# A change to a kernel

A Trainium2 kernel in raw Bass. Each change is traced through the code before it is run; then its result is given, and at the end why.

## The inputs

From the reference program:

~~~python
D_MODEL = 1024
BATCH = 1
SEQ = 1024
DEPTH = 1
DEC_BATCH = 8
DEC_SEQ = 4
PAST_LEN = 8192
PAGE_SIZE = 128
N_META = 16
CHUNK = 64
EPS = 1e-6
SSM_EXPAND = 2
D_INNER = SSM_EXPAND * D_MODEL
SSM_HEAD_DIM = 64
SSM_HEADS = D_INNER // SSM_HEAD_DIM
SSM_GROUPS = 4
SSM_STATE = 128
SSM_CONV = 4
SSM_XBC = D_INNER + 2 * SSM_GROUPS * SSM_STATE
GDN_HEADS = 8
GDN_DK = 128
GDN_DV = 128
GDN_CONV = 4
GDN_QKV = GDN_HEADS * (2 * GDN_DK + GDN_DV)
D_FF = 2816
FFN_CONV = 3
IN_SIZES = (D_INNER, SSM_XBC, SSM_HEADS, GDN_QKV, GDN_HEADS, GDN_HEADS, GDN_HEADS * GDN_DV, D_MODEL, D_MODEL)
IN_DIM = sum(IN_SIZES)
kernel_name = "hybrid_ssd_gdn_convffn_meta_step"
~~~

The reference program's inputs, by name, type and shape:

~~~text
x_prompt: float32 [1, 1024, 1024]
x_sample: float32 [8, 4, 1024]
state_ssm: float32 [1, 8, 32, 64, 128]
state_ssm_conv: float32 [1, 8, 3, 3072]
state_gdn: float32 [1, 8, 8, 128, 128]
state_gdn_conv: float32 [1, 8, 3, 3072]
state_ffn_conv: float32 [1, 8, 2, 2816]
meta_tokens: float32 [16, 1024]
norm_mix_w: float32 [1, 1024]
w_in: float32 [1, 1024, 11312]
ssm_conv_w: float32 [1, 4, 3072]
ssm_conv_b: float32 [1, 3072]
ssm_dt_bias: float32 [1, 32]
ssm_a_log: float32 [1, 32]
ssm_d: float32 [1, 32]
ssm_norm_w: float32 [1, 2048]
gdn_conv_w: float32 [1, 4, 3072]
gdn_dt_bias: float32 [1, 8]
gdn_a_log: float32 [1, 8]
gdn_norm_w: float32 [1, 128]
w_ssm_out: float32 [1, 2048, 1024]
w_gdn_out: float32 [1, 1024, 1024]
w_o: float32 [1, 1024, 1024]
norm_ffn_w: float32 [1, 1024]
w_up: float32 [1, 1024, 5632]
ffn_conv_w: float32 [1, 3, 2816]
ffn_conv_b: float32 [1, 2816]
w_down: float32 [1, 2816, 1024]
norm_f_w: float32 [1024]
~~~

## The kernel

This version passes the check below. Parts that the changes do not touch are left out, as marked.

~~~python
from contextlib import ExitStack, contextmanager
import numpy as np
import concourse.bass as bass
from concourse import mybir
ALU = mybir.AluOpType
ACT = mybir.ActivationFunctionType
AX = mybir.AxisListType.X
F32 = mybir.dt.float32
F32R = mybir.dt.float32r
BF16 = mybir.dt.bfloat16
P = 128
DM = 1024
KD = DM // P
META, SEQ, NB, NT = 16, 1024, 8, 4
TP = META + SEQ
TS = NB * NT
T = TP + TS
C = 104
# ... lines 19 to 21 left out
HG = 8
H = HS + HG
DI = HS * PS
XT, GT = 24, 24
ZT, OT = 16, 8
NTILE = XT + GT + ZT + OT + 16
NSCAN = XT + GT + ZT + OT
W4 = 4
FF, FT, W3 = 2816, 22, 3
EPS = 1e-6
# ... lines 32 to 41 left out
        self.sem, self.per = nc.alloc_semaphore(name), per
    def at(self, rnd, k=None):
        return self.per * rnd + (self.per if k is None else k) + 1
    def ahead(self, rnd):
        return self.per * rnd + 1
class Loads:
    def __init__(self, nc, name, places, dmas=1, primed=0):
        self.sems = [nc.alloc_semaphore(f"{name}{i}") for i in range(places)]
        self.dmas, self.primed = dmas, primed
    def prime(self, eng):
        for s in self.sems:
            eng.sem_inc(s, self.primed)
    def at(self, rnd):
        return 16 * self.dmas * (rnd + 1) + self.primed
    def ahead(self, rnd):
        return 16 * self.dmas * rnd + self.primed
def prime(eng, *events):
    for e in events:
        eng.sem_inc(e.sem, 1)
# ... lines 61 to 72 left out
def norm_phase(nc, tag, x, w_in, ones, hi=None, lo=None, out=None, x_in=None, con=None, masks=None):
    with phase(nc) as ctx:
        sb = allocator(ctx, nc)
        CN = NCOL[0][1]
        sq, v = sb(f"{tag}_sq", [P, 2, KD, CN]), sb(f"{tag}_v", [P, 2, KD, CN])
        w, eps, lnv, rstd = (sb(f"{tag}_{n}", s) for n, s in (("w", [P, KD]), ("eps", [P, 1]), ("ln", [P, 3, CN]),
# ... lines 79 to 85 left out
        eps_set, squared, folded, summed, ln_done, rstd_done, scaled, hi_done, lo_done = (
# ... lines 87 to 114 left out
        def _(act):
# ... lines 116 to 125 left out
            act.wait_ge(eps_set.sem, eps_set.at(0))
            for n, (c0, cn) in enumerate(NCOL):
# ... lines 128 to 130 left out
                act.activation(lnv[:, n, 0:cn], ps[:, n, 0:cn], ACT.Ln, bias=eps[:, 0:1], scale=1.0 / DM).then_inc(ln_done.sem, 1)
# ... lines 132 to 139 left out
        def _(dve):
            prime(dve, eps_set, folded, scaled, lo_done)
            dve.memset(eps[:, :], EPS).then_inc(eps_set.sem, 1)
# ... lines 143 to 191 left out
def gates_phase(nc, d, hi, lo, tab, con, sums):
    NCH = NC + 1
    with phase(nc) as ctx:
# ... lines 195 to 254 left out
        def _(act):
# ... lines 256 to 270 left out
            act.activation(tab["E"][0:C, :, :], acc[0:C, :, :], ACT.Exp).then_inc(ev["decays_done"].sem, 1)
# ... lines 272 to 282 left out
        def _(dve):
# ... lines 284 to 289 left out
            dve.memset(raw[:, :, :], 0.0).then_inc(ev["zeroed"].sem, 1)
# ... lines 291 to 293 left out
            dve.wait_ge(ev["zeroed"].sem, ev["zeroed"].at(0, 1))
# ... lines 295 to 339 left out
            dve.scalar_tensor_tensor(out=tab["nBE"][0:C, :, :], in0=tab["beta"][0:C, :, :], scalar=-1.0,
                                     in1=tab["E"][0:C, :, HS:H], op0=ALU.mult, op1=ALU.mult).then_inc(ev["be_done"].sem, 1)
# ... lines 342 to 345 left out
def project_phase(nc, d, hi, lo, scratch, sums, first, sel):
    CT = XT + GT
    UW, UP = 3 + TP + 7 * NB, TP + 7 * NB
    with phase(nc) as ctx:
# ... lines 350 to 359 left out
        consts_in = Loads(nc, "p_consts_in", 1, 3)
# ... lines 361 to 381 left out
        def _(sp):
# ... lines 383 to 385 left out
            sp.dma_start(cw[:, :, :], d["conv_w"]).then_inc(consts_in.sems[0], 16)
            sp.dma_start(cb[:, :], d["conv_b"]).then_inc(consts_in.sems[0], 16)
            sp.dma_start(old[:, :, :], d["conv_old"]).then_inc(consts_in.sems[0], 16)
            def store(m, u, i, kind):
# ... lines 390 to 394 left out
                sp.dma_start(scratch[bass.ds(m, 1)].rearrange("a p n -> p a n"), O[:, u:u + 1, :]).then_inc(stored.sems[u], 16)
            def body(m, u, i, kind):
                if not isinstance(m, int):
                    sp.wait_ge(lo_done[u].sem, lo_done[u].at(i))
                    sp.dma_start(w[:, u:u + 1, :, :],
                                         d["w_in"][bass.ds(m + 2, 1)].rearrange("a p k n -> p a k n")).then_inc(w_in.sems[u], 16)
                store(m, u, i, kind)
            def load_first(kind):
                if kind == "sigmoid":
                    for u in range(2):
                        sp.wait_ge(stored.sems[u], stored.at(NSCAN // 2 - 1))
                    sp.dma_start(sel[3 * H:3 * H + 3, :, :], sums[:, 0:C].rearrange("(a h) n -> a h n", a=3)).then_inc(
                        first_in.sems[0], 16)
                    sp.dma_start(first[:, :, :], scratch[0:NSCAN, :, 0:C].rearrange("m p n -> p m n")).then_inc(
# ... lines 409 to 474 left out
        def _(dve):
# ... lines 476 to 480 left out
            dve.wait_ge(consts_in.sems[0], consts_in.at(0))
# ... lines 482 to 486 left out
            def body(m, u, i, kind):
# ... lines 488 to 494 left out
                dve.tensor_scalar(Y[:, u, 0, 0:UP], U[:, u, 0:UP], cw[:, bass.ds(m, 1), 0:1],
                                            cb[:, bass.ds(m, 1)], ALU.mult, ALU.add).then_inc(tap[u].sem, 1)
# ... lines 497 to 504 left out
        def _(pool):
            prime(pool, *old_put, *new_got)
            pool.wait_ge(consts_in.sems[0], consts_in.at(0))
            with pool.Fori(0, CT // 2) as i:
                for u in range(2):
                    pool.wait_ge(tap[u].sem, tap[u].ahead(i))
                    pool.tensor_copy(
                        seqs(U[:, u, :])[:, :, 0:3],
                        old[:, bass.ds(2 * i + u, 1), :].rearrange("p a (b t) -> p (a b) t", t=3)).then_inc(old_put[u].sem, 1)
                    pool.wait_ge(evacuated[u].sem, evacuated[u].at(i))
                    pool.tensor_copy(new[:, bass.ds(2 * i + u, 1), 0:3], U[:, u:u + 1, TP:TP + 3]).then_inc(new_got[u].sem, 1)
                    pool.tensor_copy(
                        new[:, bass.ds(2 * i + u, 1), 3:27].rearrange("p a (b t) -> p (a b) t", t=3),
                        seqs(U[:, u, :])[:, :, 4:7]).then_inc(new_got[u].sem, 1)
EARLY = (XT - G) * 4 * TS + (NSCAN - XT + G) * TS
def early_views(early):
    flat = early[:, :, :].rearrange("p m n -> p (m n)")
    n = (XT - G) * 4 * TS
    return (flat[:, 0:n].rearrange("p (m a i) -> p m a i", a=4, i=TS),
            flat[:, n:EARLY].rearrange("p (m i) -> p m i", i=TS))
def scan_phase(nc, d, tab, con, scratch, mixed, sums, chunk0):
# ... lines 526 to 530 left out
    XG, ZG = HPG * PS, NHB * P
    tag = "scan"
    with phase(nc) as ctx:
# ... lines 534 to 536 left out
        sel = [con["selT"], buf("sel", [P, H, C], BF16)]
        cd = [chunk0, buf("chunk1", [P, NSCAN, c])]
# ... lines 539 to 543 left out
        CW = P
        D, X, TL = buf("D", [P, 2, 2, HG // 2, CW]), buf("X", [P, HG // 2, CW]), buf("TL", [P, HG // 2, CW])
        mat = buf("mat", [P, 2, HG // 2, c])
        ss, rs, lg, be = buf("ss", [P, 3, HG]), buf("rs", [P, 2, 2, HG]), buf("lg", [P, 3, HG]), buf("os", [P, 5, HG])
        ors, eps = buf("ors", [P, HG]), buf("eps", [P, 1])
# ... lines 549 to 554 left out
        S = buf("S", [P, 1, HG, P])
# ... lines 556 to 559 left out
        def both(which, pair, l, m=c):
            w = 1 << l
            n = CW if w > 16 else c // (2 * w) * 2 * w
            t = D[0:m, which, 0, pair, 0:CW]
            step = HG // 2 * CW
            return bass.AP(tensor=t.tensor, offset=t.offset, ap=[list(t.ap[0]), [2 * w, n // (2 * w)], [step + w, 2], [1, w]])
        def both_half(which, hb):
            t = D[0:c, which, 0, 2 * hb, 0:CW]
# ... lines 568 to 576 left out
            return c - (1 << l) if 2 << l > c else c // 2
        A, B, E_ = (0, 1), (2, 3), (4, 5, 6, 7)
        PAIR = B + A
        def upper(hb):
            return dec[0:c, hb, :, :].rearrange("p (x y) i -> p x y i", y=2)[:, 0::2, :, :]
        def halves(ap):
            return ap.rearrange("p (x y) i -> p x y i", y=2)
# ... lines 584 to 597 stand in the diff
        m_segL, a_decL, a_id, a_R = E("m_segL"), E("a_decL"), E("a_id"), E("a_R", 4 * (nl - 1))
        v_C, v_D1, v_D2 = E("v_C", 2), E("v_D1", 2), E("v_D2", 2)
        m_KS, m_VN, m_QS, m_AV, m_SU, m_oT = (E("m_KS", 2), E("m_VN", 2), E("m_QS", 2), E("m_AV", 2),
                                              E("m_SU", 2), E("m_oT", 2))
        m_x, m_B, m_CB, m_sseg, m_in, m_inter, m_h, m_z, m_yT = (
            E("m_x", 4), E("m_B"), E("m_CB"), E("m_sseg", 8), E("m_in", 4), E("m_inter", 4), E("m_h", 4),
            E("m_z", 4), E("m_yT", 4))
        a_qsq, a_k, a_ksq, a_ln, a_rs, a_kT, a_kbT, a_dec = (
            E("a_qsq"), E("a_k", 2), E("a_ksq"), E("a_ln"), E("a_rs"), E("a_kT", 2), E("a_kbT", 2), E("a_dec", 2))
        a_X, a_vn, a_osq, a_oln, a_ors, a_on = (E("a_X", 4 * nl), E("a_vn", 2), E("a_osq"), E("a_oln"), E("a_ors"),
                                              E("a_on"))
        a_B, a_cb, a_sdec, a_ysq, a_yln, a_yrs, a_x, a_yn = (E("a_B"), E("a_cb"), E("a_sdec", 8), E("a_ysq", 4), E("a_yln"),
                                                        E("a_yrs"), E("a_x", 4), E("a_yn", 4))
        v_vb, v_ss, v_kn, v_kbn, v_AT, v_qk, v_T, v_TTn = (
            E("v_vb", 2), E("v_ss", 2), E("v_kn"), E("v_kbn"), E("v_AT", 2), E("v_qk", 2),
            E("v_T", 4 * nl), E("v_TTn", 4 * nl))
        v_res, v_o1, v_o2, v_S0, v_S1, v_oq, v_oss, v_yg = (
            E("v_res", HG), E("v_o1", 2), E("v_o2", 2), E("v_S0"), E("v_S1", 2), E("v_oq"), E("v_oss"),
            E("v_yg", 2))
        v_xdt, v_wg, v_y1, v_tmp, v_y2, v_h0, v_h1, v_yz, v_ys = (
            E("v_xdt", 4), E("v_wg", 8), E("v_y1", 4), E("v_tmp", 4), E("v_y2", 4), E("v_h0", 4),
            E("v_h1", 4), E("v_yz", 4), E("v_ys", 4))
        v_rq, v_oqs = E("v_rq"), E("v_oqs")
        p_y0 = E("p_y0", 4)
        p_kw, p_mat, p_wx = E("p_kw"), E("p_mat", 2 * levels), E("p_wx", 4)
# ... lines 623 to 630 left out
        def at(tile, t, n=c):
            return tab[tile][0:n, bass.ds(t, 1), :].rearrange("p a m -> p (a m)")
        def decay(t, lo_, hi_):
            return tab["EL"][:, bass.ds(t, 1), lo_:hi_]
        @block.sync
        def _(sp):
            sp.dma_start(drow[:, :], d["ssm_d"].to_broadcast([P, HS])).then_inc(consts_in.sems[0], 16)
            sp.dma_start(snw[:, :], d["ssm_norm"]).then_inc(consts_in.sems[0], 16)
            sp.dma_start(gnw[:, :], d["gdn_norm"]).then_inc(consts_in.sems[0], 16)
# ... lines 640 to 647 stand in the diff
                sp.dma_start(mixed[:, :, bass.ds(t * C, C)].rearrange("m p n -> p m n"),
# ... lines 649 to 660 stand in the diff
            sp.dma_start(sel[0][3 * H:3 * H + 3, :, 0:TS], sums[:, TP:T].rearrange("(a h) n -> a h n", a=3)).then_inc(
                next_in.sems[0], 16)
            sp.dma_start(rest, scratch[XT - G:NSCAN, :, TP:T].rearrange("m p n -> p m n")).then_inc(next_in.sems[0], 16)
            for a in range(4):
                sp.dma_start(rep[:, :, a, :], scratch[0:XT - G, :, TP:T].rearrange("m p n -> p m n")).then_inc(next_in.sems[0], 16)
            sp.wait_ge(v_S1.sem, v_S1.at(NC - 1))
            sp.wait_ge(v_h1.sem, v_h1.at(NC - 1))
            sp.dma_start(d["gdn_new"][0], S[:, 0, :, :].rearrange("p h v -> p (h v)")).then_inc(state_out.sems[0], 16)
# ... lines 669 to 676 left out
        def _(pe):
            prime(pe, m_sseg, m_inter, m_in, m_h, m_z, m_k, m_x, m_v, m_B, m_CB, m_qss, m_seg, m_segL, m_kT, m_kbT, m_G,
                  m_QK, m_T, m_X, m_dTT, m_KS, m_VN, m_QS, m_AV, m_SU, m_yT, m_oT)
            ident = con["ident"]
            def turn(place, bk, tile):
                for k in range(4):
                    ins = pe.transpose(ps[0:c, bk, k * P:(k + 1) * P], cd[place][:, tile + k, :], ident[:, :])
                return ins
            def k_in(u, r):
                pe.wait_ge(loaded.sems[u], 8 * (r - u) + 16)
# ... lines 687 to 696 left out
            def body(t, u, r, first, last):
                ch = cd[u]
                def decays(bk, heads, hidden):
                    out = ps[0:c, bk, 0:4 * c]
                    pe.matmul(out, tab["naccT"][0:3 * H + 3, bass.ds(t * C, c)], heads, start=True, stop=False)
                    return pe.matmul(out, con["identb"][0:c, 0:c], hidden[0:c, 0:4 * c], start=False, stop=True)
                def of(head):
                    return sel[u][0:3 * H + 3, head:head + 4, 0:c]
                def ssd_decays(g, half):
                    n = 2 * g + half
                    if n >= 2:
                        pe.wait_ge(v_wg.sem, v_wg.at(r, n - 1))
# ... lines 709 to 712 left out
                def ssd_inter(g):
                    if g:
                        pe.wait_ge(v_yz.sem, v_yz.at(r, g))
                        pe.wait_ge(v_h1.sem, v_h1.ahead(r))
                    else:
                        pe.wait_ge(v_xdt.sem, v_xdt.at(r))
                        pe.wait_ge(a_x.sem, a_x.at(r))
                        pe.wait_ge(v_h1.sem, v_h1.ahead(r))
# ... lines 721 to 723 left out
                def ssd_inside(g):
                    if g:
                        pe.wait_ge(v_h1.sem, v_h1.at(r, g))
                    else:
                        pe.wait_ge(v_xdt.sem, v_xdt.at(r))
                    for half in range(2):
                        pe.wait_ge(v_wg.sem, v_wg.at(r, 2 * g + half + 1))
                        for k in range(4):
                            ins = pe.matmul(ps[0:c, E_[2], (4 * half + k) * PS:(4 * half + k + 1) * PS],
                                            wg[0:c, half, k, :], xdt[0:c, g * HPG + 4 * half + k, :],
                                            start=True, stop=True)
# ... lines 735 to 740 stand in the diff
                    pe.wait_ge(a_B.sem, a_B.at(r))
                    pe.wait_ge(v_y1.sem, v_y1.at(r, g + 1))
                    lhs = btok[0:c, g, :]
                    pe.matmul(ps[:, E_[2], :], lhs, wx[0:c, g * HPG:(g + 1) * HPG, :].rearrange(
                        "p h v -> p (h v)"), start=True, stop=True).then_inc(m_h.sem, 1)
                def turn_in(bk, tile):
                    return turn(u, bk, tile)
# ... lines 748 to 753 left out
                pe.wait_ge(loaded.sems[u], 8 * (r - u) + 16)
# ... lines 755 to 761 left out
                for g in range(G):
                    if first:
                        pe.wait_ge(a_k.sem, a_k.at(r))
                        pe.wait_ge(v_ss.sem, v_ss.at(r))
# ... lines 766 to 768 left out
                    if g == 1:
                        pe.wait_ge(a_dec.sem, a_dec.at(r, 1))
                        decays(A[0], sel[u][0:3 * H + 3, HS:H, 0:c].rearrange("p (x y) i -> p x y i", y=4)[:, :, 2:4, :],
                               early).then_inc(m_segL.sem, 1)
                pe.wait_ge(v_xdt.sem, v_xdt.at(r, 1))
                pe.wait_ge(a_x.sem, a_x.at(r, 1))
                turn_in(E_[0], 16).then_inc(m_B.sem, 1)
                pe.wait_ge(v_xdt.sem, v_xdt.at(r, 2))
# ... lines 777 to 789 left out
                pe.wait_ge(v_vb.sem, v_vb.at(r))
# ... lines 791 to 800 left out
                for hb in range(2):
                    pe.wait_ge(p_mat.sem, p_mat.at(r, hb + 1))
# ... lines 803 to 812 left out
                for l in range(nl):
                    g = l + 1
                    end = l == nl - 1
                    for pair in range(4):
                        hb = pair // 2
                        pe.wait_ge(p_mat.sem, p_mat.at(r, 2 * (l + 1) + hb + 1))
# ... lines 819 to 830 left out
                    if l == 3 and not last:
                        pe.wait_ge(v_wg.sem, v_wg.at(r))
                        k_in(1 - u, r + 1)
                    if l == 4 and not last:
                        pe.wait_ge(v_h1.sem, v_h1.at(r))
                        q_sizes(r + 1)
                    for pair in range(4):
# ... lines 838 to 845 left out
                        lhs = D[0:c, 1, 0, pair, 0:64] if end else TL[0:c, pair, 0:m]
# ... lines 847 to 849 left out
                        pe.matmul(ps[0:m, bk, 2 * P:2 * P + n], X[0:c, pair, 0:m],
                                  late_columns(D[0:c, 1, 1, pair, :], l + 1) if end else TL[0:c, pair, 0:n],
# ... lines 852 to 860 left out
                pe.wait_ge(zeroed.sem, zeroed.at(0))
                def with_state(bk, hb, plain):
                    for n in range(NHB):
                        hd = NHB * hb + n
                        ins = pe.matmul(ps[0:c, bk, n * P:(n + 1) * P], plain(hd),
                                        S[:, 0, hd, :], start=True, stop=True)
# ... lines 867 to 870 left out
                for hb in range(2):
# ... lines 872 to 874 left out
                    four(A[hb], hb, P, lambda n: D[0:c, (1, 0)[n % 4 // 2], 1, 2 * (n // 4) + n % 2, 0:c], lambda n: res[0:c, n, :]).then_inc(m_VN.sem, 1)
                for hb in range(2):
                    with_state(B[hb], hb, lambda n: ch[:, 24 + n, :]).then_inc(m_QS.sem, 1)
# ... lines 878 to 880 left out
                for hb in range(2):
                    pe.wait_ge(v_o1.sem, v_o1.at(r, hb + 1))
                    pe.wait_ge(p_kw.sem, p_kw.at(r))
                    four(B[hb], hb, P, lambda m: kw[0:c, m, :],
                                 lambda m: vn[0:c, m, :]).then_inc(m_SU.sem, 1)
                for g in range(G):
                    pe.wait_ge(a_yn.sem, a_yn.at(r, g + 1))
                    if g == 3:
                        pe.wait_ge(v_yz.sem, v_yz.at(r))
                    if g == 2:
                        pe.wait_ge(v_h1.sem, v_h1.at(r))
                        if not last:
                            pe.wait_ge(v_ss.sem, v_ss.at(r + 1, 1))
                    if g < 2 and not last:
                        pe.wait_ge(a_k.sem, a_k.at(r + 1, g + 1))
                    transpose_bank(pe, ps[:, E_[g], :], [
                        y[0:c, g * HPG + 2 * n:g * HPG + 2 * n + 2, :].rearrange("p h v -> p (h v)")
# ... lines 898 to 904 stand in the diff
            turn_out(last_round)
        @block.scalar
        def _(act):
# ... lines 908 to 914 stand in the diff
                    act.wait_ge(m_k.sem, m_k.at(r, hb + 1))
                    act.wait_ge(v_kn.sem, v_kn.ahead(r))
                    act.activation(kraw[0:c, NHB * hb:NHB * hb + NHB, :], bank(E_[hb], NHB, P)[0:c], ACT.Copy).then_inc(a_k.sem, 1)
                act.wait_ge(m_qss.sem, m_qss.ahead(r))
                act.activation(qsq[:, :, :], cd[u][:, 24:32, :], ACT.Square).then_inc(a_qsq.sem, 1)
            def k_squares(r):
                act.wait_ge(a_k.sem, a_k.at(r))
# ... lines 922 to 924 left out
            def kq_log(r):
                act.wait_ge(v_ss.sem, v_ss.at(r))
                act.activation(lg[0:c, 0:2, :], ss[0:c, 0:2, :], ACT.Ln, bias=eps[0:c, 0:1]).then_inc(a_ln.sem, 1)
# ... lines 928 to 930 left out
            def out_scale(r):
                act.wait_ge(v_oqs.sem, v_oqs.at(r))
                act.activation(lg[0:c, 2, :], be[0:c, 3, :], ACT.Ln, bias=eps[0:c, 0:1]).then_inc(a_oln.sem, 1)
# ... lines 934 to 940 left out
            def body(t, u, r, first, last):
                ch = cd[u]
# ... lines 943 to 954 left out
                for g in range(G):
                    act.wait_ge(v_xdt.sem, v_xdt.at(r, g + 1))
# ... lines 957 to 966 left out
                act.wait_ge(v_wg.sem, v_wg.ahead(r))
# ... lines 968 to 1003 left out
                for g in range(G):
                    act.wait_ge(v_yz.sem, v_yz.at(r, g + 1))
                    if g:
                        act.wait_ge(a_ysq.sem, a_ysq.at(r, g))
                    act.wait_ge(v_tmp.sem, v_tmp.at(r))
                    act.wait_ge(v_y2.sem, v_y2.at(r))
# ... lines 1010 to 1014 left out
                act.activation(yss[0:c, 2, :], yss[0:c, 0, :], ACT.Ln, bias=eps[0:c, 0:1], scale=1.0 / XG).then_inc(a_yln.sem, 1)
# ... lines 1016 to 1023 left out
                for g in range(G):
                    yg = y[0:c, g * HPG:(g + 1) * HPG, :]
                    act.activation(yg, yg, ACT.Copy, scale=yss[0:c, 3, g:g + 1]).then_inc(a_yn.sem, 1)
                act.wait_ge(v_o2.sem, v_o2.at(r))
                act.wait_ge(m_VN.sem, m_VN.at(r))
                act.activation(sqr[0:c, :, :], o[0:c, :, :], ACT.Square).then_inc(a_osq.sem, 1)
                if not last:
                    identities(r + 1)
# ... lines 1032 to 1057 stand in the diff
                dve.wait_ge(m_qss.sem, m_qss.at(r))
                dve.tensor_copy(ss[0:c, 1, :], ps[0:c, E_[2], 0:HG]).then_inc(v_ss.sem, 1)
                dve.wait_ge(a_ksq.sem, a_ksq.at(r))
                dve.tensor_reduce(ss[0:c, 0, :], sqr[0:c, :, :], AX, ALU.add).then_inc(v_ss.sem, 1)
            def scale_k(u, r):
                dve.wait_ge(a_rs.sem, a_rs.at(r))
                dve.wait_ge(m_kT.sem, m_kT.ahead(r))
                dve.wait_ge(p_kw.sem, p_kw.ahead(r))
# ... lines 1066 to 1078 left out
            def gate_out(r, place):
                for hb in range(2):
                    gate = cd[place][:, XT + GT + ZT + NHB * hb:XT + GT + ZT + NHB * hb + NHB, :]
# ... lines 1082 to 1084 left out
            def body(t, u, r, first, last):
                ch = cd[u]
                def group(buf_, g):
                    return buf_[0:c, g * HPG:(g + 1) * HPG, :]
                def ssd_weights(g):
                    for half in range(2):
# ... lines 1091 to 1097 left out
                        dve.tensor_tensor(wg[0:c, half, :, :], bank(E_[half], 4, c)[0:c],
                                          bmid(cbs[0:c, g, :], 4), ALU.mult).then_inc(v_wg.sem, 1)
                def ssd_inter_scale(g):
                    dve.wait_ge(m_inter.sem, m_inter.at(r, g + 1))
                    if g:
                        dve.wait_ge(v_y2.sem, v_y2.at(r, g))
                    else:
                        dve.wait_ge(a_ysq.sem, a_ysq.ahead(r))
                    dve.tensor_tensor(tmp[0:c, :].rearrange("p (h v) -> p h v", v=PS), bank(E_[3], HPG, PS)[0:c],
                                               bcast(at("E", t)[:, g * HPG:(g + 1) * HPG], PS), ALU.mult).then_inc(v_tmp.sem, 1)
                def ssd_inside_add(g):
                    dve.wait_ge(m_in.sem, m_in.at(r, g + 1))
                    dve.wait_ge(p_y0.sem, p_y0.at(r, g + 1))
                    dve.tensor_tensor(group(y, g), group(y, g), bank(E_[2], HPG, PS)[0:c], ALU.add).then_inc(v_y1.sem, 1)
                def ssd_state_decay(g):
                    hg = h[:, g * HPG:(g + 1) * HPG, :]
                    el = bcast(decay(t, g * HPG, (g + 1) * HPG).rearrange("p a h -> p (a h)"), PS)
                    dve.tensor_tensor(hg, hg, el, ALU.mult).then_inc(v_h0.sem, 1)
                def ssd_inter_add(g):
                    dve.wait_ge(v_y1.sem, v_y1.at(r, g + 1))
                    dve.wait_ge(v_tmp.sem, v_tmp.at(r, g + 1))
                    dve.tensor_tensor(group(y, g), group(y, g), tmp[0:c, :].rearrange("p (h v) -> p h v", v=PS),
                                              ALU.add).then_inc(v_y2.sem, 1)
                def ssd_state_add(g):
                    dve.wait_ge(v_h0.sem, v_h0.at(r, g + 1))
                    dve.wait_ge(m_h.sem, m_h.at(r, g + 1))
                    hv = h[:, g * HPG:(g + 1) * HPG, :].rearrange("p h v -> p (h v)")
                    dve.tensor_tensor(hv, hv, ps[:, E_[2], :], ALU.add).then_inc(v_h1.sem, 1)
                def ssd_gate(g):
                    dve.wait_ge(m_z.sem, m_z.at(r, g + 1))
                    dve.wait_ge(v_y2.sem, v_y2.at(r, g + 1))
                    dve.tensor_tensor(group(y, g), group(y, g), bank(E_[3], HPG, PS)[0:c], ALU.mult).then_inc(v_yz.sem, 1)
                beta = at("beta", t)
                for g in range(G):
                    dve.wait_ge(m_x.sem, m_x.at(r, g + 1))
                    dve.wait_ge(m_in.sem, m_in.ahead(r))
                    dve.wait_ge(p_wx.sem, p_wx.ahead(r))
                    dve.tensor_tensor(group(xdt, g), bank(E_[g], HPG, PS)[0:c],
                                               bcast(at("dt", t)[:, g * HPG:(g + 1) * HPG], PS), ALU.mult).then_inc(v_xdt.sem, 1)
# ... lines 1137 to 1140 left out
                for hb in range(2):
                    dve.wait_ge(m_v.sem, m_v.at(r, hb + 1))
                    dve.tensor_tensor(vb[0:c, heads(hb), :], bank(B[hb], NHB, P)[0:c],
                                              bcast(beta[:, heads(hb)], P), ALU.mult).then_inc(v_vb.sem, 1)
# ... lines 1145 to 1149 left out
                for hb in range(2):
                    dve.wait_ge(a_dec.sem, a_dec.at(r, hb + 1))
                    dve.wait_ge(m_G.sem, m_G.at(r, hb + 1))
                    dve.wait_ge(p_mat.sem, p_mat.ahead(r))
# ... lines 1154 to 1173 left out
                for hb in range(2):
                    dve.wait_ge(p_mat.sem, p_mat.at(r, hb + 1))
# ... lines 1176 to 1182 left out
                for l in range(nl):
                    end, w = l == nl - 1, 2 << l
                    for pair in range(4):
# ... lines 1186 to 1189 left out
                        for which, done, start in ((0, v_T, v_D1), (1, v_TTn, v_D2)):
# ... lines 1191 to 1195 left out
                            if end:
                                to = late_columns(D[0:m, which, 1, pair, :], l + 1)
# ... lines 1198 to 1212 left out
                for hb in range(2):
                    dve.wait_ge(m_KS.sem, m_KS.at(r, hb + 1))
                    dve.wait_ge(v_vb.sem, v_vb.at(r))
                    dve.wait_ge(v_ss.sem, v_ss.at(r if last else r + 1))
                    for n in range(NHB):
                        hd = NHB * hb + n
                        dve.scalar_tensor_tensor(
                            out=res[0:c, hd, :], in0=bank(B[hb], NHB, P)[0:c, n, :],
                            scalar=tab["nBE"][0:c, bass.ds(t, 1), hd:hd + 1], in1=vb[0:c, hd, :],
                            op0=ALU.mult, op1=ALU.add).then_inc(v_res.sem, 1)
                dve.wait_ge(v_res.sem, v_res.at(r))
                for hb in range(2):
                    dve.wait_ge(m_QS.sem, m_QS.at(r, hb + 1))
                    dve.tensor_tensor(o[0:c, heads(hb), :], bank(B[hb], NHB, P)[0:c],
                                              bcast(at("E", t)[:, HS + NHB * hb:HS + NHB * hb + NHB], P), ALU.mult).then_inc(v_o1.sem, 1)
                dve.tensor_tensor(S[:, 0, :, :], S[:, 0, :, :], bcast(decay(t, HS, H)[:, 0, :], P), ALU.mult).then_inc(v_S0.sem, 1)
# ... lines 1229 to 1234 left out
                for hb in range(2):
                    dve.wait_ge(m_SU.sem, m_SU.at(r, hb + 1))
                    dve.tensor_tensor(S[:, 0, heads(hb), :], S[:, 0, heads(hb), :], bank(B[hb], NHB, P),
                                              ALU.add).then_inc(v_S1.sem, 1)
                if not last:
                    scale_k(1 - u, r + 1)
                dve.tensor_tensor(be[0:c, 2, :], rs[0:c, u, 1, :], rs[0:c, u, 1, :], ALU.mult).then_inc(v_rq.sem, 1)
                for g in range(G):
# ... lines 1243 to 1257 stand in the diff
                    for hb in range(2):
                        hs = slice(2 * hb, 2 * hb + 2)
                        if l == 0:
                            pool.wait_ge(v_C.sem, v_C.at(r, hb + 1))
                            pool.wait_ge(m_X.sem, m_X.ahead(r))
                        elif l == 1:
                            pool.wait_ge(m_X.sem, m_X.ahead(r))
# ... lines 1265 to 1269 left out
                        pool.tensor_tensor(mat[0:c, l % 2, hs, :], AT[0:c, 4 * hb:4 * hb + 2, :], bmid(lev[0:c, l, :], 2),
                                                    ALU.mult).then_inc(p_mat.sem, 1)
                for g in range(G):
                    pool.wait_ge(v_xdt.sem, v_xdt.at(r, g + 1))
                    pool.wait_ge(m_h.sem, m_h.ahead(r))
                    hs = slice(g * HPG, (g + 1) * HPG)
                    pool.tensor_tensor(wx[0:c, hs, :], xdt[0:c, hs, :], bcast(at("W", t)[:, hs], PS), ALU.mult).then_inc(p_wx.sem, 1)
                    pool.wait_ge(a_x.sem, a_x.at(r, g + 1))
                    pool.tensor_tensor(y[0:c, hs, :], y[0:c, hs, :], bcast(drow[0:c, hs], PS), ALU.mult).then_inc(p_y0.sem, 1)
# ... lines 1279 to 1282 left out
                pool.tensor_tensor(kw[0:c, :, :], kn[0:c, :, :], bcast(at("W", t)[:, HS:H], P), ALU.mult).then_inc(p_kw.sem, 1)
            chunks(pool, body)
def run_phase(nc, d, tab, con, mixed, early):
    c, HB, XG = TS, HG // 2, HPG * PS
    RING, HALF = 5, NB // 2
# ... lines 1288 to 1297 left out
    sel = con["selT"]
    with phase(nc) as ctx:
# ... lines 1300 to 1306 left out
        D, X, TL = buf("D", [P, 2, 2, HB, c]), buf("X", [P, HB, c]), buf("TL", [P, HB, c])
        mat = buf("mat", [P, 2, HB, c])
        ss, rs, lg, be = buf("ss", [P, 3, HG]), buf("rs", [P, 2, HG]), buf("lg", [P, 3, HG]), buf("os", [P, 5, HG])
# ... lines 1310 to 1318 left out
        S, h, kwm = buf("S", [P, NB, HG, P]), buf("h", [P, RING, HALF, XG]), buf("kwm", [P, 2, HG, P], F32R)
# ... lines 1320 to 1334 left out
        def blocks(which, pair):
            t = D[0:c, which, 0, pair, 0:c]
            return bass.AP(tensor=t.tensor, offset=t.offset, ap=[list(t.ap[0]), [4, c // 4], [HB * c + 2, 2], [1, 2]])
        def columns(which, hb):
            t = D[0:c, which, 0, 2 * hb, 0:c]
# ... lines 1340 to 1352 left out
        consts_in, state_in, state_out, mixed_out = sem("consts_in"), sem("state_in"), sem("state_out"), sem("mixed_out")
# ... lines 1354 to 1365 left out
        v_rep, v_tab, v_ss, v_kss, v_kn, v_xdt, v_B, v_cm, v_kq, v_kr, v_vr, v_kbn, v_vb = (
            sem(n) for n in ("v_rep", "v_tab", "v_ss", "v_kss", "v_kn", "v_xdt", "v_B", "v_cm", "v_kq", "v_kr", "v_vr", "v_kbn", "v_vb"))
        v_AT, v_C, v_qk, v_wx, v_D1, v_D2, v_wg, v_o1, v_T, v_TTn, v_res = (
            sem(n) for n in ("v_AT", "v_C", "v_qk", "v_wx", "v_D1", "v_D2", "v_wg", "v_o1", "v_T", "v_TTn", "v_res"))
        v_tmp, v_y1, v_y2, v_yz, v_o2, v_h0, v_h1, v_rq, v_oss, v_oqs, v_oms = (
            sem(n) for n in ("v_tmp", "v_y1", "v_y2", "v_yz", "v_o2", "v_h0", "v_h1", "v_rq", "v_oss", "v_oqs", "v_oms"))
        v_oq, v_on, v_yg, v_yms, v_S1, v_ys = (sem(n) for n in ("v_oq", "v_on", "v_yg", "v_yms", "v_S1", "v_ys"))
        p_zero, p_wx, p_y0, p_mat, p_kw, p_h0 = (sem(n) for n in ("p_zero", "p_wx", "p_y0", "p_mat", "p_kw", "p_h0"))
        block = ctx.enter_context(nc.Block())
        @block.sync
        def _(sp):
# ... lines 1377 to 1380 left out
            sp.dma_start(drow[:, :], d["ssm_d"].to_broadcast([P, HS])).then_inc(consts_in, 16)
            sp.dma_start(snw[:, :], d["ssm_norm"]).then_inc(consts_in, 16)
            sp.dma_start(gnw[:, :], d["gdn_norm"]).then_inc(consts_in, 16)
# ... lines 1384 to 1387 left out
            for j in range(2 * G):
                sp.wait_ge(v_h1, 2 * (j + 1))
# ... lines 1390 to 1396 left out
            for b in range(0, NB, 2):
                sp.wait_ge(v_S1, b + 2)
                sp.dma_start(d["gdn_new"][1 + b:3 + b].rearrange("b p n -> p b n"),
                             S[:, b:b + 2, :, :].rearrange("p b h v -> p b (h v)")).then_inc(state_out, 16)
# ... lines 1401 to 1405 left out
        def _(pe):
# ... lines 1407 to 1450 left out
            def ssd_inside(g):
                pe.wait_ge(v_wg, g + 1)
# ... lines 1453 to 1456 left out
            def ssd_update(g):
                pe.wait_ge(v_wx, g + 1)
                pe.wait_ge(a_bm, NB * (g + 1))
                for pair in range(HALF):
                    n = HALF * g + pair
                    if n > 1:
                        pe.wait_ge(v_h1, n - 1)
# ... lines 1464 to 1481 left out
            for g in range(G):
                if g < 2:
                    pe.wait_ge(a_k, g + 1)
                elif g == 2:
                    pe.wait_ge(v_ss, 1)
# ... lines 1487 to 1504 left out
            for hb in range(2):
                pe.wait_ge(v_vb, hb + 1)
# ... lines 1507 to 1519 left out
            for hb in range(2):
                pe.wait_ge(p_mat, hb + 1)
# ... lines 1522 to 1526 left out
            for pair in range(4):
                pe.wait_ge(p_mat, 3 + pair // 2)
# ... lines 1529 to 1553 left out
            pe.wait_ge(p_kw, 1)
# ... lines 1555 to 1558 left out
            for g in range(G):
                if g + 1 < G:
                    pe.wait_ge(v_tmp, g + 1)
# ... lines 1562 to 1565 left out
                    pe.wait_ge(v_y1, g + 1)
                    ssd_inside(g + 1)
                    pe.wait_ge(v_yz, g + 1)
# ... lines 1569 to 1580 left out
            for b in range(NB):
                pe.wait_ge(a_kwm, b + 1)
                if b < 2:
                    pe.wait_ge(v_h1, HALF * G - 1 + b)
# ... lines 1585 to 1589 left out
                if b == 3:
                    pe.wait_ge(v_yz, G)
# ... lines 1592 to 1600 left out
        def _(act):
# ... lines 1602 to 1613 left out
            act.wait_ge(v_ss, 2)
            act.activation(lg[0:c, 0:2, :], ss[0:c, 0:2, :], ACT.Ln).then_inc(a_ln, 1)
            act.wait_ge(a_ln, 1)
            act.activation(rs[0:c, :, :], lg[0:c, 0:2, :], ACT.Exp, scale=-0.5).then_inc(a_rs, 1)
            def x_rows(g):
                act.wait_ge(v_xdt, g + 1)
                act.activation(y[0:c, g * HPG:(g + 1) * HPG, :], bank(E_[g], HPG, PS)[0:c], ACT.Copy).then_inc(a_x, 1)
            def ssd_decay(g):
                act.wait_ge(m_sseg, g + 1)
                if g:
                    act.wait_ge(v_wg, g)
                act.activation(sdec[0:c, :, :], bank(E_[0], HPG, c)[0:c], ACT.Exp).then_inc(a_sdec, 1)
            def weights_hi(g):
                act.wait_ge(p_wx, g + 1)
# ... lines 1628 to 1644 left out
            def size(g):
                act.wait_ge(v_yz, g + 1)
# ... lines 1647 to 1688 left out
            for g in range(G - 1):
# ... lines 1690 to 1692 left out
                if g == 1:
                    act.wait_ge(v_oms, 1)
                    act.activation(lg[0:c, 2, :], ss[0:c, 2, :], ACT.Ln).then_inc(a_oln, 1)
# ... lines 1696 to 1953 left out
class Splitter:
# ... lines 1955 to 1959 left out
        self.loaded = Loads(nc, f"{tag}_w_in", ahead)
        self.hi_done, self.lo_done, self.used = (Event(nc, f"{tag}_{n}") for n in ("w_hi", "w_lo", "w_used"))
    def load(self, sp, s, unit, place):
        if not (isinstance(s, int) and s < self.ring):
            sp.wait_ge(self.lo_done.sem, self.lo_done.ahead(s - self.ring + 1))
        sp.dma_start(self.raw[:, place:place + 1, :, :],
                     self.source[bass.ds(unit, 1)].rearrange("a p k n -> p a k n")).then_inc(self.loaded.sems[place], 16)
# ... lines 1967 to 1987 left out
def deep_phase(nc, tag, source, ku, nu, w_in, groups, gates, hi, lo):
    CN = NCOL[0][1]
# ... lines 1990 to 2121 left out
def down_phase(nc, d, source, x, ones, raw):
    CN, ku, nu = NCOL[0][1], FT // 2, 2
    total, pairs, last = 3 * KD * nu, KD // 2, len(NCOL) - 1
    with phase(nc) as ctx:
# ... lines 2126 to 2129 left out
        w, eps = sb("down_nw", [P, KD]), sb("down_eps", [P, 1])
# ... lines 2131 to 2135 left out
        y_hi, y_lo, eps_set, cleared, summed, ln_done, rstd_done = (Event(nc, f"down_{n}") for n in (
# ... lines 2137 to 2172 left out
        def _(pool):
            prime(pool, cleared, *added)
            def load(n):
                c0, cn = NCOL[n]
                for y in range(nu):
                    if n:
                        pool.wait_ge(y_lo.sem, y_lo.at(nu * (n - 1) + y))
                    pool.dma_start(raw[:, y, :, 0:cn], source[y * ku:(y + 1) * ku, :, c0:c0 + cn].rearrange(
                        "k p n -> p k n")).then_inc(raw_in.sems[y], 16)
# ... lines 2182 to 2284 left out
def residual_phase(nc, d, hi, lo, x, ones, f_hi, f_lo, w, rstd):
    CN, pairs, last = NCOL[0][1], KD // 2, len(NCOL) - 1
    with phase(nc) as ctx:
        sb = allocator(ctx, nc)
        ring = Splitter(nc, sb, "wo", d["w_o"], KD)
        sq, acc, v, eps = sb("wo_sq", [P, 2, CN]), sb("wo_acc", [P, 2, CN]), sb("wo_v", [P, 2, CN]), sb("wo_eps", [P, 1])
# ... lines 2291 to 2295 left out
        eps_set, cleared, summed, ln_done, rstd_done = (Event(nc, f"wo_{n}") for n in (
# ... lines 2297 to 2427 left out
def up_phase(nc, d, hi, lo, ffn, x, w, rstd, first):
    UW, UP = 2 + TP + 6 * NB, TP + 6 * NB
    with phase(nc) as ctx:
# ... lines 2431 to 2437 left out
        consts_in, stored, new_out = Loads(nc, "u_consts_in", 1, 3), Loads(nc, "u_stored", 1, primed=16), Loads(nc, "u_new_out", 1)
# ... lines 2439 to 2613 left out
def program(nc, d):
    scratch = nc.dram_tensor("projected", [NTILE, P, T], F32, kind="Internal").ap()
    mixed = nc.dram_tensor("mixed", [ZT + OT, P, T], F32, kind="Internal").ap()
    sums = nc.dram_tensor("decay_sums", [3 * H, T], BF16, kind="Internal").ap()
    with ExitStack() as whole:
# ... lines 2619 to 2621 left out
        with ExitStack() as to_scan:
            sb = allocator(to_scan, nc)
            tab = {"E": sb("t_E", [P, NC + 1, H]), "W": sb("t_W", [P, NC + 1, H]), "EL": sb("t_EL", [P, NC + NB, H]),
                   "dt": sb("t_dt", [P, NC + 1, HS]), "beta": sb("t_beta", [P, NC + 1, HG]),
                   "nBE": sb("t_nBE", [P, NC + 1, HG]),
                   "naccT": sb("t_naccT", [P, T], BF16)}
            scanned = to_scan.enter_context(ExitStack())
            with ExitStack() as to_project:
# ... lines 2630 to 2640 left out
                chunk0 = scanned.enter_context(nc.sbuf_tensor("chunk0", [P, NSCAN, C], F32, side="right"))
# ... lines 2642 to 2668 left out
    at = np.cumsum([0, DI, XT * P, HS, GT * P, HG, HG, HG * P, DM, DM])
# ... lines 2670 to 2717 left out
~~~

## The check

Each version is built for the chip and then run in the instruction-level simulator with its race detector on. The run must end, and the outputs must be finite and agree with the reference within bounds. A version can fail by a data race, a semaphore race, a deadlock, NaN or inf, wrong values, a read of memory that it has not written, or a refusal by the build. The simulator fills memory that was never written with NaN and refuses most reads of bytes that still belong to an earlier tile. The race detector takes semaphore waits and drains, with what follows from them, as order. Queue order serves between TensorE's matmuls and transposes, except in the row-tile case below; on another engine it does not order a compute instruction's write after an earlier compute instruction's read, whatever the distance. It also counts as data races, when nothing orders them, two engines on one PSUM bank and 32-partition quadrant, reads included; two matmuls from different row tiles of one tiling mode into one bank and quadrant; and two Pool instructions in which different Q7 cores both read or both write the same 16 partitions, the cores being counted from each operand's start partition. A wait on an engine's compute instruction covers its earlier compute instructions. Most reads of SBUF or PSUM bytes last written under another tensor's name are refused, padding included.

## Change 1, to the kernel above

~~~diff
--- before.py
+++ after.py
@@ -584,14 +584,14 @@
         def E(name, per=1):
             return Event(nc, f"{tag}_{name}", per)
         nl = levels - 1
-        loaded = Loads(nc, f"{tag}_loaded", len(cd))
+        loaded, gates_in = Loads(nc, f"{tag}_loaded", len(cd)), Loads(nc, f"{tag}_gates_in", len(cd))
         sums_in = Loads(nc, f"{tag}_sums_in", len(cd))
         stored = Loads(nc, f"{tag}_stored", len(cd))
         consts_in = Loads(nc, f"{tag}_consts_in", 1, 3)
         state_out = Loads(nc, f"{tag}_S_out", 1)
         h_out = Loads(nc, f"{tag}_h_out", 1)
         next_in = Loads(nc, f"{tag}_next_in", 1, 6)
-        zeroed = E("zeroed", 1)
+        zeroed, eps_set, sel_copied = E("zeroed", 3), E("eps_set"), E("sel_copied")
         m_k, m_v, m_qss, m_seg, m_kT, m_kbT = E("m_k", 2), E("m_v", 2), E("m_qss"), E("m_seg", 2), E("m_kT", 2), E("m_kbT", 2)
         m_G, m_QK, m_T, m_X, m_dTT = (E("m_G", 2), E("m_QK", 2), E("m_T", 2), E("m_X", 4 * nl),
                                             E("m_dTT", 4 * nl))
@@ -640,8 +640,11 @@
             def load(t, u):
                 sp.dma_start(sel[u][3 * H:3 * H + 3, :, :], sums[:, bass.ds(t * C, C)].rearrange(
                     "(a h) n -> a h n", a=3)).then_inc(sums_in.sems[u], 16)
-                sp.dma_start(cd[u][:, :, :], scratch[0:NSCAN, :, bass.ds(t * C, C)].rearrange(
+                sp.dma_start(cd[u][:, 0:XT + GT, :], scratch[0:XT + GT, :, bass.ds(t * C, C)].rearrange(
                     "m p n -> p m n")).then_inc(loaded.sems[u], 16)
+            def load_gates(t, u):
+                sp.dma_start(cd[u][:, XT + GT:, :], scratch[XT + GT:NSCAN, :, bass.ds(t * C, C)].rearrange(
+                    "m p n -> p m n")).then_inc(gates_in.sems[u], 16)
             def store(t, u):
                 sp.wait_ge(v_yg.sem, v_yg.at(t))
                 sp.wait_ge(v_ys.sem, v_ys.at(t))
@@ -649,12 +652,16 @@
                                        cd[u][:, XT + GT:, :]).then_inc(stored.sems[u], 16)
             sp.sem_inc(loaded.sems[0], 16)
             sp.sem_inc(sums_in.sems[0], 16)
+            sp.sem_inc(gates_in.sems[0], 16)
             load(1, 1)
+            load_gates(1, 1)
             with sp.Fori(0, NC // 2 - 1) as i:
                 for u in range(2):
+                    sp.wait_ge(m_QS.sem, m_QS.at(2 * i + u))
+                    load(2 * i + u + 2, u)
                     store(2 * i + u, u)
                     sp.wait_ge(stored.sems[u], stored.at(i))
-                    load(2 * i + u + 2, u)
+                    load_gates(2 * i + u + 2, u)
             store(NC - 2, 0)
             sp.wait_ge(stored.sems[0], stored.at(NC // 2 - 1))
             rep, rest = early_views(cd[0])
@@ -735,6 +742,8 @@
                     ins.then_inc(m_in.sem, 1)
                 def ssd_gate(g):
                     pe.wait_ge(v_tmp.sem, v_tmp.at(r, g + 1))
+                    if g == 0:
+                        pe.wait_ge(gates_in.sems[u], 8 * (r - u) + 16)
                     turn_in(E_[3], XT + GT + 4 * g).then_inc(m_z.sem, 1)
                 def ssd_state(g):
                     pe.wait_ge(p_wx.sem, p_wx.at(r, g + 1))
@@ -898,7 +907,7 @@
                         for n in range(4)], c, ident).then_inc(m_yT.sem, 1)
             k_in(0, 0)
             q_sizes(0)
-            pe.wait_ge(zeroed.sem, zeroed.at(0))
+            pe.wait_ge(sel_copied.sem, sel_copied.at(0))
             chunks(pe, body)
             pe.wait_ge(a_on.sem, a_on.at(last_round))
             pe.wait_ge(v_o2.sem, v_o2.at(last_round))
@@ -908,7 +917,6 @@
             prime(act, a_sdec, a_qsq, a_ksq, a_B, a_cb, a_ln, a_rs, a_dec, a_ysq, a_yln, a_yrs, a_x, a_yn, a_osq, a_oln,
                   a_ors, a_on, a_k, a_kT, a_kbT, a_X, a_vn, a_decL, a_id, a_R)
             act.preload_act_table_set("natural_log_exp_and_others")
-            act.wait_ge(zeroed.sem, zeroed.at(0))
             def k_and_q(u, r):
                 act.wait_ge(loaded.sems[u], 8 * (r - u) + 16)
                 for hb in range(2):
@@ -1032,26 +1040,22 @@
             def identities(r):
                 out = D[0:c, :, :, :, 0:c].rearrange("p a s h i -> p (a s h) i")
                 act.activation(out, bmid(con["ident"][0:c, 0:c], 2 * HG), ACT.Copy).then_inc(a_id.sem, 1)
-            identities(0)
             k_and_q(0, 0)
             k_squares(0)
+            act.wait_ge(eps_set.sem, eps_set.at(0))
             kq_log(0)
             kq_scale(0, 0)
+            act.wait_ge(zeroed.sem, zeroed.at(0, 1))
+            identities(0)
             chunks(act, body)
             out_scale(last_round)
         @block.vector
         def _(dve):
-            prime(dve, zeroed, v_wg, v_tmp, v_y1, v_h0, v_y2, v_h1, v_yz, v_xdt, v_vb, v_ss,
+            prime(dve, eps_set, sel_copied, v_wg, v_tmp, v_y1, v_h0, v_y2, v_h1, v_yz, v_xdt, v_vb, v_ss,
                   v_kn, v_kbn, v_AT, v_C, v_D1, v_D2, v_qk, v_T, v_TTn, v_res, v_o1, v_S0, v_o2,
                   v_S1, v_rq, v_oqs, v_oq, v_oss, v_ys, v_yg)
             dve.memset(ss[:, :, :], 1.0)
-            dve.memset(eps[:, :], EPS)
-            dve.memset(D[:, :, :, :, :], 0.0)
-            dve.tensor_copy(sel[1][0:3 * H, :, :], sel[0][0:3 * H, :, :])
-            dve.memset(S[:, :, :, :], 0.0)
-            dve.memset(h[:, :, :], 0.0).then_inc(zeroed.sem, 1)
-            dve.wait_ge(consts_in.sems[0], consts_in.at(0))
-            dve.wait_ge(zeroed.sem, zeroed.at(0))
+            dve.memset(eps[:, :], EPS).then_inc(eps_set.sem, 1)
             def heads(hb):
                 return slice(NHB * hb, NHB * hb + NHB)
             def kq_sizes(r):
@@ -1243,15 +1247,19 @@
                     dve.wait_ge(m_yT.sem, m_yT.at(r, g + 1))
                     dve.tensor_tensor(ch[:, XT + GT + 4 * g:XT + GT + 4 * g + 4, :], bank(E_[g], 4, c),
                                               bcast(snw[:, 4 * g:4 * g + 4], c), ALU.mult).then_inc(v_ys.sem, 1)
+            dve.tensor_copy(sel[1][0:3 * H, :, :], sel[0][0:3 * H, :, :]).then_inc(sel_copied.sem, 1)
             kq_sizes(0)
             scale_k(0, 0)
+            dve.wait_ge(zeroed.sem, zeroed.at(0, 3))
             chunks(dve, body)
             mean_square(last_round)
             out_factor(last_round, last_place)
             gate_out(last_round, last_place)
         @block.gpsimd
         def _(pool):
-            prime(pool, p_y0, p_mat, p_wx, p_kw)
+            prime(pool, zeroed, p_y0, p_mat, p_wx, p_kw)
+            for tile in (D[:, :, :, :, :], S[:, :, :, :], h[:, :, :]):
+                pool.memset(tile, 0.0).then_inc(zeroed.sem, 1)
             pool.wait_ge(consts_in.sems[0], consts_in.at(0))
             def body(t, u, r, first, last):
                 def mask(l):
~~~

### Trace

1. The hunks in diff order.
   - Events: adds `gates_in` (two semaphores), `eps_set` and `sel_copied`; `zeroed` goes from per 1 to per 3.
   - SP `load` is cut to tiles 0:48 of `cd[u]` plus `sel[u][120:123]`. `load_gates` moves tiles 48:72 on `gates_in`.
   - SP loop: the front load is issued after `m_QS`, the gates load after `stored`.
   - PE `ssd_gate`: waits for `gates_in` at g == 0. PE prologue: waits for `sel_copied` instead of `zeroed`.
   - ACT: the early `zeroed` wait goes; `eps_set` is waited before `kq_log`, and `zeroed.at(0, 1)` before `identities(0)`, which moves later.
   - DVE: keeps the memsets of `ss` and `eps`, loses those of `D`, `S`, `h` and the waits for `consts_in` and `zeroed`. The `sel` copy moves down, and `zeroed.at(0, 3)` is waited before `chunks`.
   - Pool: primes `zeroed` and memsets `D`, `S`, `h`.

2. Semaphore values of the loads. C = 104 and SEQ plus META is 1040, so NC = 10. Place 0 gets `sp.sem_inc(gates_in.sems[0], 16)`, and PE at r = 0 waits for 8*0+16 = 16. At r = 1, u = 1 it waits for 16, given by `load_gates(1, 1)`. At r = 2 it waits for 32, given by the load at i = 0, u = 0. At r = 9 it waits for 8*8+16 = 80, which is five loads of place 1 (chunks 1, 3, 5, 7, 9). Each place has one outstanding gates DMA, since the next follows `stored`, which follows `v_yg` and `v_ys` of the chunk whose gates PE already waited for. Each wait matches its full count.

3. Can the front load overwrite tiles 0:48 still in use? It waits for `m_QS.at(2 * i + u)`, full count. The QS matmuls read `ch[:, 24 + n, :]`, the q tiles. K, V, X and B are turned earlier on PE: `v_vb` depends on `m_v`, `v_xdt` on `m_x`. C tiles serve the inter-chunk product with the old `h`; PE waits for `v_h1.at(r)` at l == 4 when not last, so all four groups of the state update are over before QS. ACT reads `cd[u][:, 24:32, :]` for `a_qsq`, feeding `m_qss`, long before QS. Lines inside these helpers are left out, but the printed dependences put these reads first. No load follows a last chunk.

4. The same load writes `sel[u][3 * H:3 * H + 3]`. Its readers are PE's `decays` and `of(head)`. The SSD decays feed `v_wg` and then `v_h1`; the delta decays feed `a_dec` and `a_decL`. All are before QS. The new `loaded` increment comes after PE's and ACT's old waits on that semaphore, since `a_k` of the round leads to its QS.

5. `store` reads tiles 48:72 while the front load writes 0:48, so their bytes are disjoint. The gates load waits for `stored.at(i)`, so that reader is over. The tail's early load into `cd[0]` covers 20*128 + 28*32 = 3456 elements, inside the first 4992. It waits for the last place-0 store, as before, and that lies after QS of chunk 8.

6. Who reads the gates before they land? PE's `turn_in(E_[3], XT + GT + 4 * g)` at g == 0 is behind the new wait, and g = 1..3 follow on PE. DVE's writes `ch[:, XT + GT + 4 * g...]` and `gate_out` follow `m_z` through `v_yz` and `a_yn`. Ordered.

7. Does the new SP order deadlock? PE in chunk r needs front r+1 at l == 3. SP gives it after `m_QS` of r-1 and after the gates load of r, which waits for the store of r-2. `v_yg` of r-2 is made in DVE's body of r-1 or earlier. Gates of r+1 need the store of r-1, whose `v_yg` comes in body r. The old loop put the whole load behind that store, a stricter order. No cycle.

8. Startup cycle? PE does `k_in(0, 0)` and `q_sizes(0)` before waiting for `sel_copied`. ACT makes `a_k`, `a_qsq`, `a_ksq` without DVE's memsets. DVE copies `sel`, then waits for `m_qss` and `a_ksq`. ACT then gets `v_ss` and gives `a_rs`. Pool's memsets wait for nothing. It proceeds.

9. Values of `zeroed`: prime 1, then 2, 3, 4. `at(0, 1)` = 2 is the `D` memset, `at(0, 3)` = 4 is all three, and PE's wait before `with_state`, `at(0)`, is 4. ACT's `identities(0)` therefore follows the `D` memset.
   `h` on PE: `ssd_inter(0)` waits for `v_xdt.at(r)`, written by DVE inside `chunks`, behind `zeroed` 4. Covered. DVE's writes to `D`, `S`, `h` are behind the same wait.

10. Pool operands: `D`, `S` and `h` are SBUF tiles; the Trainium skill's GPSIMD page lists `memset` among its operations and bars only PSUM. The three outputs are different tensors and all start at partition 0, so no two different Pool cores write the same 16 partitions.

11. DVE's removed `consts_in` wait. `snw` is read late in the body, after `dve.wait_ge(p_mat.sem, p_mat.at(r, hb + 1))`, and `gnw` in `gate_out`, first called in the second body, after that wait of the first. Past its prime, Pool increments `p_mat` only after its own `consts_in` wait. Closed transitively.

12. `sel[1][0:3H]` is copied into partitions 0:120 while SP loads 120:123: disjoint. PE reads `sel[1]` after `sel_copied`. `eps` is read by ACT after `eps_set`.

13. Does removing DVE's wait expose `ss`? `dve.memset(ss[:, :, :], 1.0)` is followed by the `eps` memset, the large `sel` copy, then `dve.tensor_copy(ss[0:c, 1, :], ...)` behind `m_qss.at(0)`, which does not depend on that memset. This is a write after a write on one in-order engine, two instructions between. The stated detector rule denies queue order to a write after an earlier read, which this is not. The Trainium skill's Vector page reports that even a stale read is removed by one intervening DVE operation. ACT reads `ss` after `v_ss`, which covers the memset. No failure follows from these facts, though this is the thinnest ordering.

14. Four more semaphores join a scan phase of well over a hundred names. The allocator's lines are left out, and the printed names stay below the 256 on the core, of which some are reserved. No tile grows.

15. Weighing: the riskiest new access is the front load over `cd[u][:, 0:XT + GT, :]`, closed by `sp.wait_ge(m_QS.sem, m_QS.at(2 * i + u))`. The residue is the pair of `ss` writes, possible as a data race but not supported by the stated rule. A pass is forecast.

Verdict before the run: it passes the check (chance of passing: 72 in 100).

### Result

The version failed with a data race.

~~~text
RaceCondition: Single-core race (core 0)
WRITE(scan_ss) without proper synchronization with prior op WRITE(scan_ss) which is DVE instruction #362, but this WRITE is only synchronized with DVE instructions through #361.
Prior Instruction I-5536 : DVE Memset out=[dt.float32@scan_ss_set:[[24, 128], [1, 24]]] mode=Const constant=1065353216 
Current Instruction I-5540 : DVE TensorCopy wait:S[scan_m_qss]>=2 out=[dt.float32@scan_ss_set+8:[[24, 104], [1, 8]]] in=[dt.float32@scan_ps_set+3072:[[4096, 104], [1, 8]]]  update:S[scan_v_ss]++1
~~~

## Trying a fix

The prior instruction, I-5536, is DVE's memset of `ss`, #362; the current one, I-5540, is `kq_sizes(0)` copying into `ss[0:c, 1, :]` (offset 8). Its order reaches only #361. It waits for `m_qss.at(0)` = 2, which PE reaches through ACT's squares without that memset. The removed `zeroed` wait on DVE had covered it. Step 13 saw the pair but let queue order and two instructions between stand in for a wait; they do not. The `tensor_reduce` into `ss[0:c, 0, :]` has the same gap. DVE must wait on an increment at or after the memset: `eps_set.at(0)` = 2, given by the next memset, covers both writes. Waiting for `sel_copied` would do too, but would add the copy.

~~~diff
--- before.py
+++ after.py
@@ -1249,4 +1249,5 @@
                                               bcast(snw[:, 4 * g:4 * g + 4], c), ALU.mult).then_inc(v_ys.sem, 1)
             dve.tensor_copy(sel[1][0:3 * H, :, :], sel[0][0:3 * H, :, :]).then_inc(sel_copied.sem, 1)
+            dve.wait_ge(eps_set.sem, eps_set.at(0))
             kq_sizes(0)
             scale_k(0, 0)
~~~

The wait stands before both writes of `ss`, and the `eps` memset it counts is later on DVE than the `ss` memset. The prime gives 1 and that memset 2, with no later increment, so it neither deadlocks nor miscounts. No memory is added. The remaining risk is a second fault hidden behind this early stop, in the Pool memsets or the split loads, whose readers partly stand in left-out lines. A pass is more likely. Chance of passing: 77 in 100.

The patched version passed the check.

The run confirms that a DVE wait on `eps_set` clears the reported race; the patched version was not run on a chip. The patch cures the fault and keeps the whole change; DVE only may not start `kq_sizes(0)` before the `eps` memset is done. That PE reaches `m_qss` through ACT's squares, and that the `tensor_reduce` was exposed too, rests partly on left-out lines; no run tested the second alone.

## Why change 1 failed

The deciding rule is the check's: between an engine's compute instructions waits and drains, with what follows from them, give order, and queue order serves only between TensorE's matmuls and transposes, and not there between two matmuls from different row tiles of one tiling mode into one bank and quadrant. Before the change, one DVE wait on its last startup memset covered every earlier DVE write.

Harm on a chip is unlikely: two DVE operations stand between, and the Trainium skill's Vector page reports one intervening operation removing a stale read. That measurement is of reads, not of two writes.

The trace in hindsight. Step 13 named the exact pair and closed it wrongly: "The stated detector rule denies queue order to a write after an earlier read, which this is not." That sentence is true, but it grants no order to two DVE writes, so the step's "No failure follows from these facts" is false. The step then used a Vector page measurement of stale reads to predict the detector.

It had already noted that `m_qss.at(0)` does not depend on the memset. On that path ACT waits for `v_kn.ahead(0)` = 1, which is only DVE's prime, issued ahead of the memset, so the note was right and a race was to be expected. Step 15 repeats the error when it calls the race "not supported by the stated rule".

Step 5 miscounts: `NSCAN - XT + G` is 52, so `EARLY` is 20*128 + 52*32 = 4224, not 3456. That is still below 48*104 = 4992, so its conclusion stands. Step 14 overcounts: the printed lines of the scan phase name 97 semaphores before the change and 101 after it, not well over a hundred; that they stay below the 256 on the core, of which some are reserved, holds.

To carry over. When a startup memset and the self-wait behind it leave an engine, list every earlier read and write on that engine which the wait covered, and follow the waits of each later conflicting access back to see whether they reach an increment on a compute instruction of that engine, at or after the listed instruction, or a drain. Under this checker, in-order issue on DVE orders neither two writes nor a write after an earlier read.
